# A change to a kernel

A Trainium2 kernel in raw Bass for eight cores. Each change is traced through the code before it is run; then its result is given, and at the end why.

## The inputs

From the reference program:

~~~python
D_MODEL = 1024
BATCH = 8
SEQ = 2048
DEPTH = 2
N_EVEN = (DEPTH + 1) // 2
N_ODD = DEPTH // 2
CONV_DIM = D_MODEL // 2
CONV_WIDTH = 3
HGRN_HEADS = 4
HGRN_EXPAND = 128
HGRN_HEAD_V = (D_MODEL // 2) // HGRN_HEADS
HGRN_KEY_DIM = HGRN_HEADS * HGRN_EXPAND
HGRN_VAL_DIM = HGRN_HEADS * HGRN_HEAD_V
HGRN_CHUNK = 64
EVEN_SPLITS = [CONV_DIM] * 3 + [HGRN_KEY_DIM] * 2 + [HGRN_VAL_DIM] * 2
EVEN_IN = sum(EVEN_SPLITS)
EVEN_MIX = CONV_DIM + HGRN_VAL_DIM
RET_HEADS = 4
RET_HEAD_K = D_MODEL // RET_HEADS
RET_HEAD_V = 2 * RET_HEAD_K
RET_K_DIM = RET_HEADS * RET_HEAD_K
RET_V_DIM = RET_HEADS * RET_HEAD_V
RET_CHUNK = 128
ROPE_BASE = 10000.0
ODD_SPLITS = [RET_K_DIM, RET_K_DIM, RET_V_DIM, RET_V_DIM]
ODD_IN = sum(ODD_SPLITS)
FFN_HIDDEN = -(-(8 * D_MODEL) // (3 * 256)) * 256
EPS = 1e-6
def setup_inputs(seed: int = 0) -> dict:
    key = jax.random.key(seed)
    ks = jax.random.split(key, 16)
    f32 = jnp.float32
    def dense(k, shape, fan_in):
        return jax.random.normal(k, shape, f32) * (fan_in ** -0.5)
    def gain(k, shape):
        return 1.0 + 0.02 * jax.random.normal(k, shape, f32)
    return {
        "x": jax.random.normal(ks[0], (BATCH, SEQ, D_MODEL), f32),
        "positions": jnp.broadcast_to(jnp.arange(SEQ, dtype=jnp.int32), (BATCH, SEQ)),
        "norm_mix_w": gain(ks[1], (DEPTH, D_MODEL)),
        "norm_ffn_w": gain(ks[2], (DEPTH, D_MODEL)),
        "norm_final_w": gain(ks[3], (D_MODEL,)),
        "even_w_in": dense(ks[4], (N_EVEN, D_MODEL, EVEN_IN), D_MODEL),
        "conv_w": dense(ks[5], (N_EVEN, CONV_WIDTH, CONV_DIM), CONV_WIDTH),
        "hgrn_lb_logits": 0.1 * jax.random.normal(ks[6], (N_EVEN + 1, HGRN_KEY_DIM), f32),
        "hgrn_norm_w": gain(ks[7], (N_EVEN, HGRN_VAL_DIM)),
        "even_w_out": dense(ks[8], (N_EVEN, EVEN_MIX, D_MODEL), EVEN_MIX),
        "odd_w_in": dense(ks[9], (N_ODD, D_MODEL, ODD_IN), D_MODEL),
        "ret_norm_w": gain(ks[10], (N_ODD, RET_V_DIM)),
        "odd_w_out": dense(ks[11], (N_ODD, RET_V_DIM, D_MODEL), RET_V_DIM),
        "ffn_w_in": dense(ks[12], (DEPTH, D_MODEL, 2 * FFN_HIDDEN), D_MODEL),
        "ffn_w_out": dense(ks[13], (DEPTH, FFN_HIDDEN, D_MODEL), FFN_HIDDEN),
    }
~~~

## The kernel

This version passes the check below. Parts that the changes do not touch are left out, as marked.

~~~python
import math
import numpy as np
import concourse.bass as bass
import concourse.mybir as mybir
from concourse.bass_utils import run_bass_kernel_spmd
F32 = mybir.dt.float32
BF16 = mybir.dt.bfloat16
I32 = mybir.dt.int32
AF = mybir.ActivationFunctionType
ALU = mybir.AluOpType
D = 1024
KD = 8
FF = 2816
SL = 2048
T = SL // 128
GS = 512
NG = SL // GS
TPG = GS // 128
NJ = 4 * NG
NU = 4 * NG
NT = 4 * T
NR = 4 * NG
EPS = 1e-6
TWO_PI = 2.0 * math.pi
CW1 = 6.28125
CW2 = TWO_PI - CW1
ARENA = 16144
NS = 12
NXN = 3
NOT = 3
HS, HB, LNC = 48, 52, 56
ROPE = 18
EV, F0, RT, F1, FIN = 0, 1, 2, 3, 4
def ffn_groups():
    return [[0, 1], [2, 3, 4], [5, 6, 7], [8, 9, 10]]
def weight_schedule():
    L = []
    def in_tile(tag, name, pieces):
        L.append((tag, "in", name, pieces))
    def out_tile(tag, name, r0):
        L.append((tag, "out", name, r0))
    def half_tile(tag, name, k0, c0):
        L.append((tag, "half", name, (k0, c0)))
    for cp in range(2):
        for nm in "acb":
# ... lines 46 to 54 left out
    def ffn(l):
        for grp in ffn_groups():
            for jp in grp:
                in_tile(("ffg", l, jp), ("ffn_w_in", l), [(jp * 256, 256)])
                in_tile(("ffu", l, jp), ("ffn_w_in", l), [(FF + jp * 256, 256)])
            for jp in grp:
                out_tile(("ffo", l, jp), ("ffn_w_out", l), jp * 256)
# ... lines 62 to 91 left out
class Signal:
    def __init__(self, nc, name, values):
        self.sem = nc.semaphore(name).__enter__()
        self.name = name
        self.n = 0
        self.values = values
    def mark(self, ins, *event, by=1):
        self.n += by
        ins.then_inc(self.sem, by)
        self.values[(self.name,) + event] = self.n
        return self.n
    def at(self, *event):
        return self.values.get((self.name,) + event, 1)
class Banks:
    def __init__(self, nc, values):
        self.ps = [nc.psum_tensor("pm%d" % i, [128, 512], F32).__enter__() for i in range(8)]
        self.full = [Signal(nc, "bank_full%d" % i, values) for i in range(8)]
        self.free = [Signal(nc, "bank_free%d" % i, values) for i in range(8)]
        self.where = {}
    def take(self, pe, bank, *use):
        self.where[use] = bank
        pe.wait_ge(self.free[bank], self.full[bank].n)
        return self.ps[bank]
    def fill(self, ins, *use):
        self.full[self.where[use]].mark(ins, *use)
    def release(self, ins, *use):
        ins.then_inc(self.free[self.where[use]].sem, 1)
    def of(self, *use):
        return self.ps[self.where[use]]
    def filled(self, *use):
        b = self.where[use]
        return self.full[b], self.full[b].at(*use)
    def freed(self, *use):
        b = self.where[use]
        return self.free[b], self.full[b].at(*use)
class Engine:
    def __init__(self, e):
        self.e = e
        self.past = {}
    def wait_ge(self, signal, value):
        if self.past.get(signal.name, 0) < value:
            self.e.wait_ge(signal.sem, value)
            self.past[signal.name] = value
class Norm:
    def __init__(self, p):
        self.p = p
        self.n = 0
    def step(self):
        n = self.n
        self.n += 1
        if n < T:
            yield ("ms", self.p, n)
        if 1 <= n < T + 1:
            yield ("scale", self.p, n - 1)
        if 3 <= n < T + 3:
            yield ("flip", self.p, n - 3)
    def upto(self, t):
        while self.n < t + 4:
            yield from self.step()
def program_steps():
    np0, npf, np1, npg = Norm(EV), Norm(F0), Norm(RT), Norm(F1)
    count = {"gate_up": 0, "rope": 0}
    def gate_up(l, norm, gi, li, jp, ci, g, begin=False):
        yield from norm.upto(g * TPG + TPG - 1)
        yield ("gate_up", l, gi, li * 2 + ci, jp, ci, g, count["gate_up"] % 2)
        count["gate_up"] += 1
        if begin:
            return
        if norm.n < T + 3:
            yield from norm.step()
        elif l == 0:
            yield ("rope", count["rope"])
            count["rope"] += 1
    def norm_step():
        for s in np0.step():
            yield s
            if s[0] == "scale" and s[2] >= 8:
                yield ("load", 1 if s[2] < T - 1 else 2)
    def job(name, j):
        if 0 <= j < NJ:
            yield (name, j)
    yield from np0.upto(TPG - 1)
    for u in range(NU):
        g = u % 8 // 2
        if u < 8:
            while np0.n < g * TPG + TPG + 3:
                yield from norm_step()
            yield from norm_step()
        yield ("conv", u)
        if u == 3:
            yield ("bounds",)
        if u < 7:
            yield from norm_step()
        elif u == 7:
            yield ("used", [(nm, 0) for nm in "acb"])
        elif u % 2 == 0:
            yield from job("prod", u // 2 - 5)
            yield ("proj", u // 2 - 4)
        else:
            yield ("log", u // 2 - 4)
            yield ("exp", u // 2 - 4)
    yield ("conv_end",)
    yield ("used", [(nm, 1) for nm in "acb"])
    yield ("recurrence",)
    for i in range(T + 2):
        j = i + TPG
        yield from job("prod", j - 1)
        if 1 <= i <= T:
            yield ("rec", i - 1)
        yield from job("proj", j)
        if NJ - 4 <= j < NJ:
            yield ("used", [("qf", j % 4)])
        npf_steps = list(npf.step()) if i >= 3 else []
        for s in npf_steps:
            if s[0] != "ms":
                yield s
        if 1 <= i <= T:
            yield ("y", i - 1)
        if i < T:
            yield ("gate", i)
        yield from job("log", j)
        if i < T:
            yield ("V", i)
        if i == T + 1:
            yield ("even_end",)
            for ci in range(2):
                yield from gate_up(0, npf, 0, 0, 0, ci, 0, begin=True)
        if i >= 2:
            yield ("yflip", i - 2)
# ... lines 221 to 249 left out
    def rotary(n):
        r = n + 6
        if r < 4 * NR:
            yield ("rotary", r // 4, r % 4)
            if r % 16 == 15:
                yield ("used", [("rq", r // 16), ("rk", r // 16)])
    def before_retention(t):
        yield from np1.step()
        if 8 <= t < 14:
            yield from rotary(t - 14)
    yield ("ffn", 0)
    yield from ffn(0, npf, before_retention, begun=(0,))
# ... lines 262 to 290 left out
    def final(t):
        yield ("final", t)
    yield ("ffn", 1)
    yield from ffn(1, npg, final, begun=(0,))
    yield ("final", T)
class Arena:
    def __init__(self, t, nelem):
        self.t = t
        self.off = 0
        self.top = nelem
    def reset(self, off=0):
        self.off = off
    def f(self, n):
        o = self.off
        self.off += (n + 15) // 16 * 16
        assert self.off <= self.top, (self.off, self.top)
        return self.t[:, o:o + n]
    def b(self, n):
        return self.f((n + 1) // 2).bitcast(BF16)[:, 0:n]
    def f_top(self, n):
        self.top -= (n + 15) // 16 * 16
        assert self.off <= self.top, (self.off, self.top)
        return self.t[:, self.top:self.top + n]
def emit(values):
    nc = bass.Bass("TRN2", target_bir_lowering=False, dynamic_dma_scratch_size=4096)
    dr = {}
    def din(name, shape, dt=F32):
        dr[name] = nc.dram_tensor(name, shape, dt, kind="ExternalInput").ap()
# ... lines 319 to 332 left out
    out_d = nc.dram_tensor("out", [SL, D], F32, kind="ExternalOutput").ap()
    xv = dr["x"].rearrange("(t p) d -> p t d", p=128)
    ov = out_d.rearrange("(t p) d -> p t d", p=128)
    def sbt(name, shape, dt):
        return nc.sbuf_tensor(name, shape, dt).__enter__()
# ... lines 338 to 352 left out
    nst = sbt("nst", [128, 64], F32)
    AR = Arena(sbt("arena", [128, ARENA], F32), ARENA)
    qs, th, lg, ex = (AR.f(GS) for _ in range(4))
    edge = AR.f(4 * 48).rearrange("p (h c) -> p h c", h=4)
    G = AR.f(4 * T).rearrange("p (h c) -> p h c", h=4)
# ... lines 358 to 372 left out
    for _ in range(2):
# ... lines 374 to 407 left out
    def sig(name):
        return Signal(nc, name, values)
    x_in = [sig("x_in%d" % t) for t in range(T)]
# ... lines 411 to 416 left out
    ident_ok, half_ok, mean_sq, xn_ok = sig("ident_ok"), sig("half_ok"), sig("mean_sq"), sig("xn_ok")
# ... lines 418 to 425 left out
    bk = Banks(nc, values)
    w_done = {}
    order = list(program_steps())
    def slot(tag):
        return windex[tag] % NS
    def w_at(tag):
        return w_in[slot(tag)], 16 * (windex[tag] // NS + 1)
    def w_cols(tag):
        return ring[:, slot(tag), :].rearrange("p (k c) -> p k c", k=8)
    def w_half(tag):
        return ring[:, slot(tag), :].rearrange("p (k c) -> p k c", k=4)
    def w_rows(tag):
        return ring[:, slot(tag), :].rearrange("p (r c) -> p r c", r=2)
    def h_ready(p, t):
        if p == EV:
            return x_in[t], 16
        return bk.freed(*{F0: ("mix_out", t, 1), RT: ("down", 0, 3, t, 1), F1: ("ret_out", NT - T + t, 1), FIN: ("down", 1, 3, t, 1)}[p])
    def xn_ready(p, t):
        return (xn_dve, xn_dve.at(t)) if p == EV and t < TPG else (xn_ok, xn_ok.at(p, t))
    def unit(u):
        return u // 8, u % 8 // 2, u % 2
    def tensor_program(eng):
        pe = Engine(eng)
        rot = {"pm": 0, "flip": 0, "any": 0, "rec": 0, "ret": 0}
        def bank6():
            rot["pm"] += 1
            return (rot["pm"] - 1) % 6
        def bank2():
            rot["flip"] += 1
            return 6 + (rot["flip"] - 1) % 2
        def bank8():
            rot["any"] += 1
            return (rot["any"] - 1) % 8
        def bank7():
            rot["rec"] += 1
            return (rot["rec"] - 1) % 7
        def bank_ret():
            rot["ret"] += 1
            return (0, 1, 5)[(rot["ret"] - 1) % 3]
        def project(out, lhs, rhs, use):
            n = len(lhs)
            for i in range(n):
                mm = eng.matmul(out, lhsT=lhs[i], rhs=rhs[i], start=i == 0, stop=i == n - 1)
            bk.fill(mm, *use)
        def flip(out, src, n, use):
            for k in range(n):
                tr = eng.transpose(out=out[:, k * 128:(k + 1) * 128], in_=src[:, k * 128:(k + 1) * 128], identity=ident[:])
            bk.fill(tr, *use)
        def hn_cols(g):
            return [hnT[:, k, g * GS:(g + 1) * GS] for k in range(KD)]
        def hn_rows(t):
            return [hnT[:, k, t * 128:(t + 1) * 128] for k in range(KD)]
        stage = "even"
        for s in order:
            if s[0] in ("ffn", "recurrence", "retention"):
                stage = s[0]
            elif s[0] == "flip":
                _, p, t = s
                pt = bk.take(pe, {"even": bank8, "recurrence": bank7, "ffn": bank2, "retention": lambda: 6}[stage](), "flip", p, t)
                pe.wait_ge(ident_ok, ident_ok.at())
                pe.wait_ge(*xn_ready(p, t))
                flip(pt[:, :].bitcast(BF16), xn[t % NXN][:], KD, ("flip", p, t))
            elif s[0] == "conv":
                u = s[1]
                cp, g, ci = unit(u)
                pe.wait_ge(*bk.freed("flip", EV, g * TPG + TPG - 1))
                cs = slice(ci * 128, (ci + 1) * 128)
                for nm in "acb":
                    w = w_cols((nm, cp))
                    p = bk.take(pe, bank8(), "conv", nm, u)
                    pe.wait_ge(*w_at((nm, cp)))
                    project(p[:, 0:GS], [w[:, k, cs] for k in range(KD)], hn_cols(g), ("conv", nm, u))
                    w_done[(nm, cp)] = ("conv", nm, u)
            elif s[0] == "proj":
                j = s[1]
                g, hh = j // 4, j % 4
                w = w_cols(("qf", hh))
                pe.wait_ge(*w_at(("qf", hh)))
                pq = bk.take(pe, bank8() if stage == "even" else bank7(), "q", j)
                project(pq[:, 0:GS], [w[:, k, 0:128] for k in range(KD)], hn_cols(g), ("q", j))
                pf = bk.take(pe, bank8() if stage == "even" else bank7(), "f", j)
                project(pf[:, 0:GS], [w[:, k, 128:256] for k in range(KD)], hn_cols(g), ("f", j))
                w_done[("qf", hh)] = ("f", j)
            elif s[0] in ("V", "gate"):
                nm, t = s
                tag = "hi" if nm == "V" else "hg"
                p = bk.take(pe, bank7(), nm, t)
                for i in range(2):
                    pe.wait_ge(*w_at((tag, i)))
                    w_done[(tag, i)] = (nm, t)
                project(p[:, :], hn_rows(t), [w_half((tag, k // 4))[:, k % 4, :] for k in range(KD)], (nm, t))
            elif s[0] == "scores":
                t = s[1]
                g = t // TPG
                b, lo = g % 2, (t % TPG) * 128
                q_, k_ = qt[b], kt[b]
                if t < T - 1:
                    pt = bk.take(pe, bank7(), "k_flip", t)[:, :].bitcast(BF16)
                    pe.wait_ge(kt_ok, kt_ok.at(4 * g + 3))
                    for hh in range(4):
                        tr = eng.transpose(out=pt[:, hh * 128:(hh + 1) * 128], in_=k_[:, hh, lo:lo + 128], identity=ident[:])
                    bk.fill(tr, "k_flip", t)
                pv = bk.take(pe, bank7(), "scores", t)[:, :].rearrange("p (h i) -> p h i", h=4)
                pe.wait_ge(kt_ok, kt_ok.at(4 * g + 3))
                pe.wait_ge(qt_ok, qt_ok.at(4 * g + 3))
# ... lines 531 to 534 left out
            elif s[0] == "rec":
                t = s[1]
                g = t // TPG
                b, sl = g % 2, slice((t % TPG) * 128, (t % TPG + 1) * 128)
                po = bk.take(pe, 7, "o", t)
# ... lines 540 to 563 left out
            elif s[0] == "mix_out":
                _, t, half = s
                p = bk.take(pe, bank7(), "mix_out", t, half)
                pe.wait_ge(*bk.freed("conv", "b", NU - 1))
                for i in range(4):
                    pe.wait_ge(*w_at(("eo", i)))
                    w_done[("eo", i)] = ("mix_out", t, half)
                pe.wait_ge(*bk.freed("yflip", t))
# ... lines 572 to 574 left out
            elif s[0] == "gate_up":
                _, l, gi, c, jp, ci, g, _ = s
                cs = slice(ci * 128, (ci + 1) * 128)
                pe.wait_ge(*bk.freed("flip", F0 if l == 0 else F1, g * TPG + TPG - 1))
                for nm in ("ffg", "ffu"):
                    w = w_cols((nm, l, jp))
                    p = bk.take(pe, bank6(), nm, l, gi, c, g)
                    pe.wait_ge(*w_at((nm, l, jp)))
                    project(p[:, 0:GS], [w[:, k, cs] for k in range(KD)], hn_cols(g), (nm, l, gi, c, g))
                    w_done[(nm, l, jp)] = (nm, l, gi, c, g)
            elif s[0] == "down":
# ... lines 586 to 588 left out
                for half in range(2):
                    p = bk.take(pe, bank6(), "down", l, gi, t, half)
                    for j in range(nk):
                        pe.wait_ge(*bk.freed("ffu", l, gi, j, t // TPG))
                    for jp in grp:
                        pe.wait_ge(*w_at(("ffo", l, jp)))
                        w_done[("ffo", l, jp)] = ("down", l, gi, t, half)
                    project(p[:, :], [aT[:, j, t * 128:(t + 1) * 128] for j in range(nk)],
                            [w_rows(("ffo", l, grp[j // 2]))[:, j % 2, half * 512:(half + 1) * 512] for j in range(nk)],
                            ("down", l, gi, t, half))
            elif s[0] == "rotary":
                _, G_, part = s
                hh, g = G_ // 4, G_ % 4
                tag = ("r" + "qk"[part // 2], hh)
                pe.wait_ge(*bk.freed("flip", RT, g * TPG + TPG - 1))
                p = bk.take(pe, bank6() if stage == "ffn" else bank_ret(), "rotary", G_, part)
                pe.wait_ge(*w_at(tag))
                w = w_cols(tag)[:, :, (part % 2) * 128:(part % 2 + 1) * 128]
                project(p[:, 0:GS], [w[:, k, :] for k in range(KD)], hn_cols(g), ("rotary", G_, part))
                w_done[tag] = ("rotary", G_, part)
            elif s[0] in ("ret_v", "ret_g"):
# ... lines 610 to 612 left out
                p = bk.take(pe, bank_ret(), s[0], n)
                pe.wait_ge(*bk.freed("flip", RT, t))
                for i in range(2):
                    pe.wait_ge(*w_at((nm, hh, i)))
                    w_done[(nm, hh, i)] = (s[0], n)
                project(p[:, :], hn_rows(t), [w_half((nm, hh, k // 4))[:, k % 4, :] for k in range(KD)], (s[0], n))
# ... lines 619 to 646 left out
            elif s[0] == "ret_flip":
                n = s[1]
                pt = bk.take(pe, 6, "ry_flip", n)[:, 0:256].bitcast(BF16)
                pe.wait_ge(ys_ok, ys_ok.at(n))
                flip(pt, y_sb[n % 2], 4, ("ry_flip", n))
            elif s[0] == "ret_out":
                _, n, half = s
                hh = n // T
                p = bk.take(pe, bank_ret(), "ret_out", n, half)
                pe.wait_ge(*bk.freed("ry_flip", n))
                for i in range(2):
                    pe.wait_ge(*w_at(("ro", hh, i)))
                    w_done[("ro", hh, i)] = ("ret_out", n, half)
                project(p[:, :], [yT[n % 2][:, j, :] for j in range(4)],
                        [w_rows(("ro", hh, j // 2))[:, j % 2, half * 512:(half + 1) * 512] for j in range(4)],
                        ("ret_out", n, half))
    def scalar_program(eng):
        act = Engine(eng)
        cpk_in.mark(eng.dma_start(out=cpk[:], in_=dr["c_small"]), by=16)
        ident_in.mark(eng.dma_start(out=ident_f[:], in_=dr["c_ident"]), by=16)
        def last_tap(u):
            cp, g, ci = unit(u)
            act.wait_ge(*bk.freed("conv", "c", u))
            if u >= 2:
                act.wait_ge(*bk.freed("conv", "b", u - 2))
            tap = cvw[:, 8 + 2 * cp + ci:9 + 2 * cp + ci]
            tc_ok.mark(eng.activation(out=tcv[u % 2], in_=ub[ci][g % 2][:, 2:2 + GS], func=AF.Copy, scale=tap), u)
        junk_last = (mean_sq, 0)
        sgt_last = [None, None]
        for s in order:
            if s[0] == "ms" or (s[0] == "final" and s[1] < T):
                p, t = (s[1], s[2]) if s[0] == "ms" else (FIN, s[1])
                act.wait_ge(*h_ready(p, t))
                if p > EV:
                    act.wait_ge(*xn_ready(p - 1, t))
                act.wait_ge(*junk_last)
                sq = eng.activation(out=junk[:], in_=h[:, t, :], func=AF.Square, scale=1.0, accum_out=nst[:, t:t + 1])
                junk_last = mean_sq, mean_sq.mark(sq, p, t)
            elif s[0] == "conv":
                u = s[1]
                cp, g, ci = unit(u)
                if u >= 4:
                    act.wait_ge(*bk.freed("conv", "b", u - 4))
                if g > 0:
                    act.wait_ge(*bk.freed("conv", "c", u - 2))
                    u_edge.mark(eng.activation(out=ub[ci][g % 2][:, 0:2], in_=ub[ci][1 - g % 2][:, GS:GS + 2], func=AF.Copy, scale=1.0), u)
                act.wait_ge(*bk.filled("conv", "a", u))
                cp_ = eng.activation(out=ub[ci][g % 2][:, 2:2 + GS], in_=bk.of("conv", "a", u)[:, 0:GS], func=AF.Copy, scale=1.0)
                bk.release(cp_, "conv", "a", u)
                if u > 0:
                    last_tap(u - 1)
            elif s[0] == "bounds":
                act.wait_ge(lb_dve, lb_dve.at("diff"))
                lb_act.mark(eng.activation(out=small[:, 40:44], in_=small[:, 36:40], func=AF.Sigmoid, scale=1.0), "sig")
                lb_act.mark(eng.activation(out=small[:, 44:48], in_=small[:, 36:40], func=AF.Sigmoid, scale=-1.0), "one_minus")
                act.wait_ge(lb_dve, lb_dve.at("half"))
                lb_act.mark(eng.activation(out=small[:, 56:60], in_=small[:, 48:52], func=AF.Ln, scale=1.0), "ln")
            elif s[0] == "conv_end":
                last_tap(NU - 1)
            elif s[0] == "proj":
                j = s[1]
                act.wait_ge(*bk.filled("q", j))
                if j >= 1:
                    act.wait_ge(qt_ok, qt_ok.at(j - 1))
                bk.release(eng.activation(out=qs, in_=bk.of("q", j)[:, 0:GS], func=AF.Silu, scale=1.0), "q", j)
                act.wait_ge(*bk.filled("f", j))
                if j >= 1:
                    act.wait_ge(kt_ok, kt_ok.at(j - 1))
                bk.release(eng.activation(out=th, in_=bk.of("f", j)[:, 0:GS], func=AF.Tanh, scale=0.5), "f", j)
            elif s[0] == "log":
                j = s[1]
# ... lines 718 to 720 left out
                act.wait_ge(*bk.freed("f", j))
                ln = eng.activation(out=lg, in_=th, func=AF.Ln, scale=small[:, HS + hh:HS + hh + 1], bias=small[:, HB + hh:HB + hh + 1])
                lg_ok.mark(ln, j)
            elif s[0] == "exp":
                j = s[1]
                g, hh = j // 4, j % 4
                act.wait_ge(ex_ok, ex_ok.at(j))
                act.wait_ge(act_step, act_step.mark(eng.activation(out=lg, in_=ex, func=AF.Exp, scale=-1.0)))
                up = eng.activation(out=ex, in_=ex, func=AF.Exp, scale=1.0, bias=small[:, LNC + hh:LNC + hh + 1])
                exp_ok.mark(up, j)
                g1 = G[:, hh, 4 * g:4 * g + 4]
                act.wait_ge(gsum_ok, gsum_ok.at(j))
                gexp_ok.mark(eng.activation(out=g1, in_=g1, func=AF.Exp, scale=1.0), j)
            elif s[0] == "V":
                t = s[1]
                act.wait_ge(*bk.filled("V", t))
                if t == 0:
                    act.wait_ge(*bk.freed("conv", "b", NU - 1))
                bk.release(eng.activation(out=V_c[t % 2], in_=bk.of("V", t)[:, :], func=AF.Copy, scale=1.0), "V", t)
            elif s[0] == "gate":
# ... lines 741 to 759 left out
            elif s[0] == "gate_up":
# ... lines 761 to 766 left out
                sgt_last[i2] = ("ffu", l, gi, c, g)
            elif s[0] == "rope" and s[1] < 4 * ROPE and s[1] % ROPE in (11, 17):
                n = s[1]
                cb = n // ROPE
                act.wait_ge(rope_dve, rope_dve.at(n - 1))
                to = (sinT if n % ROPE == 11 else cosT)[:, cb * 512:(cb + 1) * 512]
                rope_sin.mark(eng.activation(out=to, in_=xn[0][:].bitcast(F32), func=AF.Sin, scale=1.0), n)
            elif s[0] == "ret_v":
                n = s[1]
                act.wait_ge(*bk.filled("ret_v", n))
                bk.release(eng.activation(out=V_sb[n % 2], in_=bk.of("ret_v", n)[:, :], func=AF.Copy, scale=1.0), "ret_v", n)
            elif s[0] == "ret_flip":
                n = s[1]
                act.wait_ge(*bk.filled("ry_flip", n))
                pt = bk.of("ry_flip", n)[:, 0:256].bitcast(BF16)
                cp = eng.activation(out=yT[n % 2], in_=pt.rearrange("p (j c) -> p j c", j=4), func=AF.Copy, scale=1.0)
                bk.release(cp, "ry_flip", n)
            elif s[0] == "ret_norm":
                n = s[1]
                bn = bnst[n % 2]
                act.wait_ge(*bk.filled("r_o", n))
                act.wait_ge(rstd_ok, rstd_ok.at(n))
                if n > 0:
                    act.wait_ge(ys_ok, ys_ok.at(n - 1))
                yy = eng.activation(out=y1, in_=bk.of("r_o", n)[:, :], func=AF.Identity, scale=bn[:, 11:12], bias=bn[:, 12:13])
                bk.release(yy, "r_o", n)
            elif s[0] == "ret_g":
                n = s[1]
                act.wait_ge(*bk.filled("ret_g", n))
                if n >= 2:
                    act.wait_ge(ys_ok, ys_ok.at(n - 2))
                bk.release(eng.activation(out=gsb[n % 2], in_=bk.of("ret_g", n)[:, :], func=AF.Silu, scale=1.0), "ret_g", n)
    def vector_program(eng):
        dve = Engine(eng)
        def h_add(t, half, *use):
            dve.wait_ge(*bk.filled(*use))
            hs = h[:, t, half * 512:(half + 1) * 512]
            bk.release(eng.tensor_tensor(out=hs, in0=bk.of(*use)[:, :], in1=hs, op=ALU.add), *use)
        dve.wait_ge(ident_in, 16)
        ident_ok.mark(eng.tensor_copy(out=ident[:], in_=ident_f[:]))
        dve.wait_ge(cpk_in, 16)
        lb_dve.mark(eng.tensor_tensor(out=small[:, 36:40], in0=lbl[:, 0:4], in1=lbl[:, 4:8], op=ALU.subtract), "diff")
        half_ok.mark(eng.memset(nst[:, 62:63], -0.5))
        dve_step.mark(eng.memset(edge[:, :, 0:1], 0.0))
        for ci in range(2):
            dve_step.mark(eng.memset(ub[ci][0][:, 0:2], 0.0), "ub")
        def other_taps(u):
            cp, g, ci = unit(u)
            cc = 2 * cp + ci
            src, tc_ = ub[ci][g % 2], tcv[u % 2]
            dve.wait_ge(tc_ok, tc_ok.at(u))
            if g > 0:
                dve.wait_ge(u_edge, u_edge.at(u))
            dve_step.mark(eng.scalar_tensor_tensor(out=tc_, in0=src[:, 1:1 + GS], scalar=cvw[:, 4 + cc:5 + cc], in1=tc_, op0=ALU.mult, op1=ALU.add))
            dve.wait_ge(dve_step, dve_step.n)
            dve_step.mark(eng.scalar_tensor_tensor(out=tc_, in0=src[:, 0:GS], scalar=cvw[:, cc:cc + 1], in1=tc_, op0=ALU.mult, op1=ALU.add))
            dve.wait_ge(dve_step, dve_step.n)
            dve.wait_ge(*bk.filled("conv", "b", u))
            mx = eng.tensor_tensor(out=mixc[:, cc, g * GS:(g + 1) * GS], in0=bk.of("conv", "b", u)[:, 0:GS], in1=tc_, op=ALU.mult)
            bk.release(mx, "conv", "b", u)
        for s in order:
            if s[0] == "flip":
                _, p, t = s
                dve.wait_ge(*bk.filled("flip", p, t))
                pt = bk.of("flip", p, t)[:, :].bitcast(BF16).rearrange("p (k c) -> p k c", k=KD)
                to = eng.tensor_tensor(out=hnT[:, :, t * 128:(t + 1) * 128], in0=pt, in1=nw[p].unsqueeze(2).to_broadcast([128, KD, 128]),
                                       op=ALU.mult)
                bk.release(to, "flip", p, t)
            elif s[0] == "scale" and s[1] == EV and s[2] < TPG:
                _, p, t = s
                dve.wait_ge(root_ok, root_ok.at(t))
                if t >= NXN:
                    dve.wait_ge(*bk.filled("flip", p, t - NXN))
                xn_dve.mark(eng.tensor_scalar(out=xn[t % NXN][:], in0=h[:, t, :], scalar1=nst[:, 32 + t:33 + t], scalar2=None, op0=ALU.mult), t)
            elif s[0] == "conv":
                u = s[1]
                cp, g, ci = unit(u)
                src = ub[ci][g % 2]
                if cp == 1 and g == 0:
                    dve.wait_ge(*bk.freed("conv", "b", u - 4))
                    dve_step.mark(eng.memset(src[:, 0:2], 0.0))
                dve.wait_ge(*bk.filled("conv", "c", u))
                dve.wait_ge(*bk.freed("conv", "a", u))
                uc = eng.tensor_tensor(out=src[:, 2:2 + GS], in0=bk.of("conv", "c", u)[:, 0:GS], in1=src[:, 2:2 + GS], op=ALU.mult)
                bk.release(uc, "conv", "c", u)
                if cp == 1 and g == 0:
                    dve.wait_ge(dve_step, dve_step.n)
                if u > 0:
                    other_taps(u - 1)
            elif s[0] == "bounds":
                dve.wait_ge(lb_act, lb_act.at("one_minus"))
                lb_dve.mark(eng.tensor_scalar(out=small[:, 48:52], in0=small[:, 44:48], scalar1=0.5, scalar2=None, op0=ALU.mult), "half")
                dve.wait_ge(lb_dve, lb_dve.at("half"))
                lb_dve.mark(eng.tensor_tensor(out=small[:, 52:56], in0=small[:, 40:44], in1=small[:, 48:52], op=ALU.add), "bias")
            elif s[0] == "conv_end":
                other_taps(NU - 1)
            elif s[0] == "log":
                j = s[1]
                g, hh = j // 4, j % 4
                dve.wait_ge(smask_in, 16)
                dve.wait_ge(lg_ok, lg_ok.at(j))
                if j >= 1:
                    dve.wait_ge(qt_ok, qt_ok.at(j - 1))
                dve_step.mark(eng.tensor_tensor_scan(out=ex, data0=smask[:, 0:GS], data1=lg, initial=0.0, op0=ALU.mult, op1=ALU.add))
                dve.wait_ge(dve_step, dve_step.n)
                edge_ok.mark(eng.tensor_copy(out=edge[:, hh, 8 * g + 1:8 * g + 9], in_=ex.rearrange("p (c j) -> p c j", j=64)[:, :, 63]), j)
                e2 = edge[:, hh, 8 * g:8 * g + 8].rearrange("p (c two) -> p c two", two=2)
# ... lines 874 to 882 left out
            elif s[0] == "recurrence":
                dve.wait_ge(*bk.freed("conv", "b", NU - 1))
                for i in range(2):
                    zero_ok.mark(eng.memset(sTc[i][64:128, :, 0:64], 0.0))
# ... lines 887 to 899 left out
            elif s[0] == "rec" and s[1] < T - 1:
                t = s[1]
                pk = bk.of("kv", t)
                dve.wait_ge(*bk.filled("kv", t))
                dve.wait_ge(gexp_ok, gexp_ok.at(4 * (t // TPG) + 3))
                if t > 0:
                    dve.wait_ge(st_ok, st_ok.at(t))
# ... lines 907 to 977 left out
            elif s[0] == "rotary":
# ... lines 979 to 985 left out
                if part % 2 == 0:
                    if G_ > 0 or part > 0:
                        dve.wait_ge(rot_ok, rot_ok.at(G_ if part else G_ - 1, 0 if part else 1, 1))
                    eng.tensor_tensor(out=tt[0], in0=p[:, :], in1=cosT[:, al], op=ALU.mult)
                    bk.release(eng.tensor_tensor(out=tt[2], in0=p[:, :], in1=sinT[:, al], op=ALU.mult), "rotary", G_, part)
# ... lines 991 to 1004 left out
            elif s[0] == "ret_mix":
# ... lines 1006 to 1017 left out
                if t < T - 1:
                    for a in range(2):
                        dve.wait_ge(*bk.filled("r_kv", n, a))
                        pkv = bk.of("r_kv", n, a)
                        if t == 0:
                            if hh > 0:
                                dve.wait_ge(stb_ok, stb_ok.at(n - 2))
                            up = eng.tensor_copy(out=Ur[:, a, :], in_=pkv[:, :])
                        else:
                            dve.wait_ge(*bk.freed("r_kv", n - 1, a))
                            dve.wait_ge(stb_ok, stb_ok.at(n - 1))
                            up = eng.scalar_tensor_tensor(out=Ur[:, a, :], in0=Ur[:, a, :], scalar=gC, in1=pkv[:, :], op0=ALU.mult, op1=ALU.add)
                        bk.release(up, "r_kv", n, a)
            elif s[0] == "ret_out":
# ... lines 1032 to 1034 left out
                h_add(n % T, half, "ret_out", n, half)
            elif s[0] == "final" and s[1] >= 1:
                u = s[1] - 1
                dve.wait_ge(fw_in, 16)
                dve.wait_ge(rs_ok, rs_ok.at(u))
                if u >= NOT:
                    dve.wait_ge(out_done[u % NOT], 16 * (u // NOT))
                ot_ok.mark(eng.scalar_tensor_tensor(out=ot[u % NOT], in0=h[:, u, :], scalar=nst[:, 32 + u:33 + u], in1=fw, op0=ALU.mult, op1=ALU.mult), u)
    def pool_program(eng):
        pool = Engine(eng)
        issued, used = 0, set()
        def load_weights(issued, limit):
            while issued < limit and (issued < NS or issued - NS in used):
                if issued >= NS:
                    pool.wait_ge(*bk.filled(*w_done[wlist[issued - NS][0]]))
                w_in[issued % NS].mark(eng.dma_start(out=ring[:, issued % NS, :], in_=dr["wtiles"][issued]), by=16)
                issued += 1
            return issued
        def root(p, t):
            pool.wait_ge(half_ok, half_ok.at())
            pool.wait_ge(mean_sq, mean_sq.at(p, t))
            pool_step.mark(eng.tensor_scalar(out=nst[:, 16 + t:17 + t], in0=nst[:, t:t + 1], scalar1=1.0 / D, scalar2=EPS, op0=ALU.mult, op1=ALU.add))
            pool.wait_ge(pool_step, pool_step.n)
            return eng.tensor_tensor(out=nst[:, 32 + t:33 + t], in0=nst[:, 16 + t:17 + t], in1=nst[:, 62:63], op=ALU.pow)
        issued = load_weights(issued, 3)
        for s in order:
            if s[0] == "load":
                issued = load_weights(issued, issued + s[1])
            elif s[0] == "used":
                used |= {windex[tag] for tag in s[1]}
                issued = load_weights(issued, len(wlist))
            elif s[0] == "scale" and s[1] == EV and s[2] < TPG:
                root_ok.mark(root(EV, s[2]), s[2])
            elif s[0] == "scale":
                _, p, t = s
                pool_step.mark(root(p, t))
                pool.wait_ge(pool_step, pool_step.n)
                if t >= NXN:
                    pool.wait_ge(*bk.filled("flip", p, t - NXN))
                elif p > EV:
                    pool.wait_ge(*bk.filled("flip", p - 1, T - NXN + (t - T) % NXN))
                if p == RT and t < 2:
                    pool.wait_ge(rope_sin, rope_sin.at(4 * ROPE - 1))
                xn_ok.mark(eng.tensor_scalar(out=xn[t % NXN][:], in0=h[:, t, :], scalar1=nst[:, 32 + t:33 + t], scalar2=1.0, op0=ALU.mult, op1=ALU.mult), p, t)
            elif s[0] == "final" and s[1] >= 1:
                rs_ok.mark(root(FIN, s[1] - 1), s[1] - 1)
            elif s[0] == "log":
# ... lines 1082 to 1084 left out
                mid = edge[:, hh, 8 * g + 1:8 * g + 9].rearrange("p (c two) -> p c two", two=2)[:, :, 0:1]
                pool.wait_ge(edge_ok, edge_ok.at(j))
                ex_ok.mark(eng.tensor_tensor(out=first, in0=first, in1=mid.to_broadcast([128, TPG, 64]), op=ALU.subtract), j)
            elif s[0] == "prod":
                j = s[1]
                g, hh = j // 4, j % 4
                if g >= 2:
                    pool.wait_ge(*bk.filled("o", 4 * g - 5))
                pool.wait_ge(exp_ok, exp_ok.at(j))
                qt_ok.mark(eng.tensor_tensor(out=qt[g % 2][:, hh, :], in0=qs, in1=ex, op=ALU.mult), j)
            elif s[0] == "recurrence":
                pool.wait_ge(gwn_in, 16)
                gwn_ok.mark(eng.tensor_scalar(out=gwn, in0=gwn, scalar1=-1.0, scalar2=1.0, op0=ALU.mult, op1=ALU.mult))
            elif s[0] == "gate":
                t = s[1]
                pool.wait_ge(gwn_ok, gwn_ok.at())
                pool.wait_ge(*bk.freed("gate", t))
                gate_ok.mark(eng.tensor_tensor(out=gate[t % 2], in0=gate[t % 2], in1=gwn, op=ALU.mult), t)
            elif s[0] == "rec":
                t = s[1]
                hs = hst[t % 2]
                pool.wait_ge(head_sq, head_sq.at(t, 3))
                pool_step.mark(eng.tensor_scalar(out=hs[:, 4:8], in0=hs[:, 0:4], scalar1=1.0 / 128, scalar2=EPS, op0=ALU.mult, op1=ALU.add))
                pool.wait_ge(pool_step, pool_step.n)
                head_rs.mark(eng.tensor_tensor(out=hs[:, 8:12], in0=hs[:, 4:8], in1=nst[:, 62:63].to_broadcast([128, 4]), op=ALU.pow), t)
                if t < T - 1:
                    n = t + 1
                    pool.wait_ge(*bk.freed("kv", t))
                    pool.wait_ge(gexp_ok, gexp_ok.at(4 * (n // TPG) + 3))
                    st_ok.mark(eng.tensor_tensor(out=st4[n % 2], in0=U4[:, :, :], in1=G[:, :, n:n + 1].to_broadcast([128, 4, 128]), op=ALU.mult), n)
            elif s[0] == "rotary" and s[2] % 2 == 1:
                _, G_, part = s
                dst = (qT if part == 1 else kT)[G_ % 3]
                if G_ >= 3:
                    pool.wait_ge(*bk.filled("r_o", 4 * G_ - 9))
                pool.wait_ge(rot_in, rot_in.at(G_, part // 2))
                rot_ok.mark(eng.tensor_tensor(out=dst[:, 0, :], in0=tt[0], in1=tt[1], op=ALU.subtract), G_, part // 2, 0)
                pool.wait_ge(*bk.freed("rotary", G_, part))
                rot_ok.mark(eng.tensor_tensor(out=dst[:, 1, :], in0=tt[2], in1=tt[3], op=ALU.add), G_, part // 2, 1)
            elif s[0] == "ret_mix":
# ... lines 1125 to 1127 left out
                bn = bnst[n % 2]
                pool.wait_ge(var_ok, var_ok.at(n))
                pool_step.mark(eng.tensor_tensor(out=bn[:, 11:12], in0=bn[:, 10:11], in1=nst[:, 62:63], op=ALU.pow))
                pool.wait_ge(pool_step, pool_step.n)
                rstd_ok.mark(eng.tensor_scalar(out=bn[:, 12:13], in0=bn[:, 8:9], scalar1=bn[:, 11:12], scalar2=-1.0, op0=ALU.mult, op1=ALU.mult), n)
                if t < T - 1:
                    pool.wait_ge(*bk.freed("r_kv", n, 1))
                    stb_ok.mark(eng.tensor_scalar(out=stb[n % 2], in0=Ur[:, :, :], scalar1=gC, scalar2=1.0, op0=ALU.mult, op1=ALU.mult), n)
            elif s[0] == "ret_norm":
                n = s[1]
                pool.wait_ge(*bk.freed("r_o", n))
                pool.wait_ge(gs_ok, gs_ok.at(n))
                if n >= 2:
                    pool.wait_ge(*bk.filled("ry_flip", n - 2))
                ys_ok.mark(eng.tensor_tensor(out=y_sb[n % 2], in0=y1, in1=gsb[n % 2], op=ALU.mult), n)
            elif s[0] == "ret_g":
                n = s[1]
                pool.wait_ge(rnw_in[n // T % 2], 16 * (n // T // 2 + 1))
                pool.wait_ge(*bk.freed("ret_g", n))
                gs_ok.mark(eng.tensor_tensor(out=gsb[n % 2], in0=gsb[n % 2], in1=rnw[n // T % 2], op=ALU.mult), n)
    def sync_program(eng):
        sp = Engine(eng)
        for t in range(T):
            x_in[t].mark(eng.dma_start(out=h[:, t, :], in_=xv[:, t, :]), by=16)
        cmask_in.mark(eng.dma_start(out=cmask[:], in_=dr["c_mask"]), by=16)
        smask_in.mark(eng.dma_start(out=smask[:], in_=dr["c_smask"]), by=16)
        gwn_in.mark(eng.dma_start(out=gwn, in_=dr["hgrn_norm_w"].partition_broadcast(128)), by=16)
        for cb in range(4):
            if cb == 0:
                sp.wait_ge(*bk.freed("flip", F0, T - 1))
            else:
                sp.wait_ge(rope_sin, rope_sin.at(cb * ROPE - 1))
            pos_in.mark(eng.dma_start(out=xn[1][:].bitcast(I32), in_=dr["positions"][:, cb * 512:(cb + 1) * 512].partition_broadcast(128)), by=16)
        rmask_in.mark(eng.dma_start(out=smask[:], in_=dr["c_rmask"]), by=16)
        rvec_in.mark(eng.dma_start(out=rvec[:, 0:12], in_=dr["c_rvec"]), by=16)
        for hh in range(4):
            if hh == 1:
                sp.wait_ge(*bk.freed("down", 0, 3, T - 1, 1))
            elif hh > 1:
                sp.wait_ge(gs_ok, gs_ok.at((hh - 1) * T - 1))
            rnw_in[hh % 2].mark(eng.dma_start(out=rnw[hh % 2], in_=dr["ret_norm_w"][:, hh * 512:(hh + 1) * 512].partition_broadcast(128)), by=16)
        sp.wait_ge(*bk.freed("rotary", NR - 1, 3))
        fw_in.mark(eng.dma_start(out=fw, in_=dr["norm_final_w"].partition_broadcast(128)), by=16)
        for t in range(T):
            sp.wait_ge(ot_ok, ot_ok.at(t))
            out_done[t % NOT].mark(eng.dma_start(out=ov[:, t, :], in_=ot[t % NOT]), by=16)
        for i in range(NOT):
            sp.wait_ge(out_done[i], out_done[i].n)
    with nc.Block() as block:
        block.tensor(tensor_program)
# ... lines 1178 to 1182 left out
def build_program():
    values = {}
    emit(values)
    return emit(values)
# ... lines 1187 to 1205 left out
def small_pack(inputs):
    f = lambda a: np.asarray(a, np.float32)
    res = np.zeros((128, 64), np.float32)
    res[:, 0:16] = f(inputs["norm_mix_w"]).reshape(2, KD, 128).transpose(2, 0, 1).reshape(128, 16)
    res[:, 16:32] = f(inputs["norm_ffn_w"]).reshape(2, KD, 128).transpose(2, 0, 1).reshape(128, 16)
    res[:, 32:44] = f(inputs["conv_w"])[0].reshape(3, 4, 128).transpose(2, 0, 1).reshape(128, 12)
    res[:, 44:52] = f(inputs["hgrn_lb_logits"]).reshape(2, 4, 128).transpose(2, 0, 1).reshape(128, 8)
    res[:, 52] = (10000.0 ** (-np.arange(128, dtype=np.float64) / 128)).astype(np.float32)
    return res
# ... lines 1215 to 1233 left out
_CACHE = {}
def kernel(**inputs):
    x = np.asarray(inputs["x"])
    B, SL, _ = x.shape
    if SL not in _CACHE:
        _CACHE[SL] = build_program()
    nc = _CACHE[SL]
    maps = make_in_maps(inputs, B, SL)
    res = run_bass_kernel_spmd(nc, maps, core_ids=list(range(B)))
    return np.stack([np.asarray(r["out"]) for r in res.results], axis=0).astype(np.float32)
~~~

## The check

Each version is built for the chip and then run in the instruction-level simulator with its race detector on. The run must end, and the outputs must be finite and agree with the reference within bounds. A version can fail by a data race, a semaphore race, a deadlock, NaN or inf, wrong values, a read of memory that it has not written, or a refusal by the build. The simulator fills memory that was never written with NaN and refuses most reads of bytes that still belong to an earlier tile.

## Change 1, to the kernel above

~~~diff
--- before.py
+++ after.py
@@ -133,23 +133,24 @@
             self.e.wait_ge(signal.sem, value)
             self.past[signal.name] = value
 class Norm:
-    def __init__(self, p):
+    def __init__(self, p, scale_lag=1, flip_lag=3):
         self.p = p
         self.n = 0
+        self.scale_lag, self.flip_lag = scale_lag, flip_lag
     def step(self):
         n = self.n
         self.n += 1
         if n < T:
             yield ("ms", self.p, n)
-        if 1 <= n < T + 1:
-            yield ("scale", self.p, n - 1)
-        if 3 <= n < T + 3:
-            yield ("flip", self.p, n - 3)
+        if 0 <= n - self.scale_lag < T:
+            yield ("scale", self.p, n - self.scale_lag)
+        if 0 <= n - self.flip_lag < T:
+            yield ("flip", self.p, n - self.flip_lag)
     def upto(self, t):
-        while self.n < t + 4:
+        while self.n < t + self.flip_lag + 1:
             yield from self.step()
 def program_steps():
-    np0, npf, np1, npg = Norm(EV), Norm(F0), Norm(RT), Norm(F1)
+    np0, npf, np1, npg = Norm(EV, 0, 1), Norm(F0), Norm(RT), Norm(F1)
     count = {"gate_up": 0, "rope": 0}
     def gate_up(l, norm, gi, li, jp, ci, g, begin=False):
         yield from norm.upto(g * TPG + TPG - 1)
@@ -173,21 +174,21 @@
     yield from np0.upto(TPG - 1)
     for u in range(NU):
         g = u % 8 // 2
-        if u < 8:
-            while np0.n < g * TPG + TPG + 3:
-                yield from norm_step()
+        if 2 <= u < 6:
+            yield from norm_step()
             yield from norm_step()
         yield ("conv", u)
         if u == 3:
             yield ("bounds",)
-        if u < 7:
-            yield from norm_step()
+        if u < 2:
+            for _ in range(2 * u + 1):
+                yield from norm_step()
         elif u == 7:
             yield ("used", [(nm, 0) for nm in "acb"])
-        elif u % 2 == 0:
+        elif u >= 8 and u % 2 == 0:
             yield from job("prod", u // 2 - 5)
             yield ("proj", u // 2 - 4)
-        else:
+        elif u >= 8:
             yield ("log", u // 2 - 4)
             yield ("exp", u // 2 - 4)
     yield ("conv_end",)
@@ -489,13 +490,14 @@
                 u = s[1]
                 cp, g, ci = unit(u)
                 pe.wait_ge(*bk.freed("flip", EV, g * TPG + TPG - 1))
-                cs = slice(ci * 128, (ci + 1) * 128)
                 for nm in "acb":
                     w = w_cols((nm, cp))
-                    p = bk.take(pe, bank8(), "conv", nm, u)
-                    pe.wait_ge(*w_at((nm, cp)))
-                    project(p[:, 0:GS], [w[:, k, cs] for k in range(KD)], hn_cols(g), ("conv", nm, u))
-                    w_done[(nm, cp)] = ("conv", nm, u)
+                    for v in {0: (0, 1), 1: ()}.get(u, (u,)):
+                        cs = slice((v % 2) * 128, (v % 2 + 1) * 128)
+                        p = bk.take(pe, bank8(), "conv", nm, v)
+                        pe.wait_ge(*w_at((nm, cp)))
+                        project(p[:, 0:GS], [w[:, k, cs] for k in range(KD)], hn_cols(g), ("conv", nm, v))
+                        w_done[(nm, cp)] = ("conv", nm, v)
             elif s[0] == "proj":
                 j = s[1]
                 g, hh = j // 4, j % 4
@@ -685,6 +687,8 @@
             elif s[0] == "conv":
                 u = s[1]
                 cp, g, ci = unit(u)
+                if u > 0:
+                    last_tap(u - 1)
                 if u >= 4:
                     act.wait_ge(*bk.freed("conv", "b", u - 4))
                 if g > 0:
@@ -693,8 +697,6 @@
                 act.wait_ge(*bk.filled("conv", "a", u))
                 cp_ = eng.activation(out=ub[ci][g % 2][:, 2:2 + GS], in_=bk.of("conv", "a", u)[:, 0:GS], func=AF.Copy, scale=1.0)
                 bk.release(cp_, "conv", "a", u)
-                if u > 0:
-                    last_tap(u - 1)
             elif s[0] == "bounds":
                 act.wait_ge(lb_dve, lb_dve.at("diff"))
                 lb_act.mark(eng.activation(out=small[:, 40:44], in_=small[:, 36:40], func=AF.Sigmoid, scale=1.0), "sig")
@@ -802,11 +804,11 @@
             dve.wait_ge(*bk.filled(*use))
             hs = h[:, t, half * 512:(half + 1) * 512]
             bk.release(eng.tensor_tensor(out=hs, in0=bk.of(*use)[:, :], in1=hs, op=ALU.add), *use)
+        half_ok.mark(eng.memset(nst[:, 62:63], -0.5))
         dve.wait_ge(ident_in, 16)
         ident_ok.mark(eng.tensor_copy(out=ident[:], in_=ident_f[:]))
         dve.wait_ge(cpk_in, 16)
         lb_dve.mark(eng.tensor_tensor(out=small[:, 36:40], in0=lbl[:, 0:4], in1=lbl[:, 4:8], op=ALU.subtract), "diff")
-        half_ok.mark(eng.memset(nst[:, 62:63], -0.5))
         dve_step.mark(eng.memset(edge[:, :, 0:1], 0.0))
         for ci in range(2):
             dve_step.mark(eng.memset(ub[ci][0][:, 0:2], 0.0), "ub")
@@ -842,6 +844,8 @@
                 u = s[1]
                 cp, g, ci = unit(u)
                 src = ub[ci][g % 2]
+                if u > 0:
+                    other_taps(u - 1)
                 if cp == 1 and g == 0:
                     dve.wait_ge(*bk.freed("conv", "b", u - 4))
                     dve_step.mark(eng.memset(src[:, 0:2], 0.0))
@@ -851,8 +855,6 @@
                 bk.release(uc, "conv", "c", u)
                 if cp == 1 and g == 0:
                     dve.wait_ge(dve_step, dve_step.n)
-                if u > 0:
-                    other_taps(u - 1)
             elif s[0] == "bounds":
                 dve.wait_ge(lb_act, lb_act.at("one_minus"))
                 lb_dve.mark(eng.tensor_scalar(out=small[:, 48:52], in0=small[:, 44:48], scalar1=0.5, scalar2=None, op0=ALU.mult), "half")
@@ -1056,6 +1058,7 @@
             pool_step.mark(eng.tensor_scalar(out=nst[:, 16 + t:17 + t], in0=nst[:, t:t + 1], scalar1=1.0 / D, scalar2=EPS, op0=ALU.mult, op1=ALU.add))
             pool.wait_ge(pool_step, pool_step.n)
             return eng.tensor_tensor(out=nst[:, 32 + t:33 + t], in0=nst[:, 16 + t:17 + t], in1=nst[:, 62:63], op=ALU.pow)
+        pool.wait_ge(x_in[1], 16)
         issued = load_weights(issued, 3)
         for s in order:
             if s[0] == "load":
@@ -1148,6 +1151,8 @@
     def sync_program(eng):
         sp = Engine(eng)
         for t in range(T):
+            if t == TPG:
+                sp.wait_ge(*w_at(("a", 0)))
             x_in[t].mark(eng.dma_start(out=h[:, t, :], in_=xv[:, t, :]), by=16)
         cmask_in.mark(eng.dma_start(out=cmask[:], in_=dr["c_mask"]), by=16)
         smask_in.mark(eng.dma_start(out=smask[:], in_=dr["c_smask"]), by=16)
~~~

### Trace

1. Hunks in order.
 - `Norm` gains `scale_lag`, `flip_lag`; only `np0` uses (0, 1). This moves the `ms`/`scale`/`flip` order for EV (xn slots, nst columns, bank8 rotation).
 - The `u` loop of `program_steps` places norm steps and `load` steps anew.
 - PE `conv`: step 0 projects units 0 and 1, step 1 projects nothing; the bank order changes.
 - ACT `conv`: `last_tap(u - 1)` moves ahead of the edge and the copy (tcv, ub, tc_ok).
 - DVE: the `half_ok` memset moves first; `other_taps(u - 1)` moves ahead of the multiply.
 - Pool waits for x_in[1] before the first three weight loads.
 - SP waits for w_in[0] before x tile 4.

2. Are all EV steps still emitted? Step n gives ms n, scale n, flip n-1. `upto(3)` runs while n < 5: n = 0..4, so flips 0..3. After u=0 comes n=5 (flip 4); after u=1, n=6,7,8 (flips 5-7). Before u=2: n=9,10 (flips 8, 9); before u=3: 11,12 (10, 11); before u=4: 13,14 (12, 13); before u=5: 15,16 (14, 15). That is 17 steps with 16 ms, 16 scales and 16 flips. `conv` waits for `freed("flip", EV, g * TPG + TPG - 1)`: conv 0 needs flip 3, conv 2 needs 7, conv 4 needs 11, conv 6 needs 15. Each is earlier in PE order, so `where` has its key. The other norms keep lags 1 and 3, and `t + 3 + 1` equals the old bound.

3. Do the loads still fill the ring? Scales 8..15 all come through `norm_step`: seven loads of 1 and one of 2, nine in all, plus 3 gives 12 = NS. The `used` step at u=7 stays. The two `elif u >= 8` branches give proj at u = 8, 10, 12, 14 and log/exp at the odd units, as before; u = 2..6 fall to no branch, where the old code gave nothing but norm steps.

4. Does the xn ring stay safe? In DVE order: scale 0, scale 1, flip 0, scale 2, flip 1, scale 3, which waits for `filled("flip", p, 0)`. PE's flip 0 needs only scale 0. Pool scale 4 waits for flip 1 filled, scale 8 for flip 5, scale 15 for flip 12; each lies two flips behind the flip emitted in the same step. PE's flip waits for `xn_ready`. No circle is found here.

5. Can the new conv order starve bank8? Takes by number: f0-f3 in banks 0-3, a0 4, a1 5, c0 6, c1 7, b0 0, b1 1, f4 2, f5 3, f6 4, f7 5, f8 6, f9 7, a2 0, c2 1, b2 2.
 - f6 needs a0, released by ACT at conv 0. f7 needs a1, released by ACT at conv 1, whose leading `last_tap(0)` needs only `freed("conv", "c", 0)`, from DVE's conv 0.
 - f9 needs c1, from DVE's conv 1. DVE reaches it after flip 4, which PE filled earlier, and after `other_taps(0)`, which needs tc_ok(0) and b0, both available.
 - a2 needs b0, from DVE's conv 1. c2 needs b1: released by `other_taps(1)`, which now opens DVE's conv 2, ahead of the wait for c2. It needs tc_ok(1), which opens ACT's conv 2 and needs only c1 freed. The suspected circle (c2 waits for b1, which sits behind c2) therefore does not exist in this order.

6. Middle and last trips. f10 3, f11 4, a3 5, c3 6, b3 7, f12 0 (a2), f13 1 (c2), a4 2 (b2, freed at DVE conv 3), c4 3, b4 4, f14 5 (a3), f15 6 (c3), a5 7 (b3, conv 4), c5 0, b5 1, a6 2 (a4), c6 3, b6 4 (b4, conv 5), a7 5, c7 6, b7 7 (a5), a8 0 (c5), c8 1 (b5, conv 6), b8 2, q0 3 (c6), f0 4 (b6, conv 7), a9 5, c9 6, b9 7 (b7, conv 8). From there two units and one proj take exactly eight banks: b10 needs b8 (DVE conv 9), q1 needs q0 from ACT's proj 0. Every release lies in a step that needs no later PE fill.

7. Does moving `last_tap` break tcv or ub? tcv[u % 2] is rewritten after `freed("conv", "b", u - 2)`. It reads ub after `freed("conv", "c", u)`, so the multiply is complete. The copy for u waits for b of u-4, which follows DVE's last reads of that buffer (same ci, g-2). The edge waits for c of u-2, which produced columns GS:GS+2. All these waits travel with the moved lines.

8. Does DVE keep its read-after-write waits? The Trainium skill's Vector engine page warns that DRAIN does not make a same-engine read after a write safe. `other_taps(u)` reads what the multiply wrote; its tc_ok(u) comes through ACT's wait on c freed, which is that multiply's completion. The initial memset of ub[ci][0][:, 0:2] is covered by the same chain, being earlier on the in-order queue. At u=8 and 9 the memset of `src[:, 0:2]` waits for b of u-4 and is followed by `dve.wait_ge(dve_step, dve_step.n)` before any reader. The two tap updates of tc_ keep their own waits.

9. Is unit 1 computed correctly by PE? v=1 uses `v % 2` = 1, columns 128:256, and group 0; the key is ("conv", nm, 1). `w_done` ends at v=7 for cp 0 and v=15 for cp 1, as the pool's refill wait expects.

10. Can SP and Pool lock each other? Pool waits for x_in[1]; SP issues that at t=1, before its own wait at t=4. Pool then loads weights without any other wait, w_in[0] reaches 16, and SP goes on. ACT's ms 4 only stalls until then. Any order among DMAs is taken from their semaphores alone, as the DMA page asks.

11. Could the SP wait on w_in[0] be met by another increment? The second increment of slot 0 follows `filled` of conv a 7, which needs flip 15, xn 15, mean_sq 15 and x_in[15], issued by SP after its wait. The order closes. x_in[1] has a single increment.

12. `half_ok` moved first: the column nst[:, 62:63] is still written before pool's `half_ok` wait; the ident and cpk waits are unchanged. ms writes other nst columns. Some lines of program_steps and the buffer placements are left out; the printed hunks leave the end-of-phase events on conv b 15 as they were.

13. Weighing: no fault was found. The riskiest new access is PE's take of bank 1 for c2 while b1 occupies it; it is closed by `other_taps(u - 1)` standing ahead of DVE's wait for c, with `last_tap(u - 1)` first on ACT. The forecast is that the version passes.

Verdict before the run: it passes the check (chance of passing: 92 in 100).

### Result

The version passed the check. It also gave the right result on a Trainium2 chip.

## Why change 1 passed

A near version deadlocked:

~~~text
DeadlockException: Deadlock detected!
simulate(): machine quiescent with 5 timeline(s) still parked — deadlock:
  Core 0: PE waits for ACT, ACT waits for PE.
  Core 0: PE is stuck at I-206 (EventSemaphore, just before kernel.py:469): bank_free1 (Sem189) is 1 and must be >= 2. ACT I-11296 (Activation, kernel.py:717) would add 1, but comes 152 instructions after I-11144, where ACT is stuck; 238 more instructions would add to it.
  Core 0: ACT is stuck at I-11144 (EventSemaphore, just before kernel.py:696): bank_full5 (Sem185) is 2 and must be >= 3. PE I-251 (Matmult, kernel.py:469) would add 1, but comes 45 instructions after I-206, where PE is stuck; 235 more instructions would add to it.
[cut]
~~~

From that version to this one:

~~~diff
--- before.py
+++ after.py
@@ -688,4 +688,6 @@
                 u = s[1]
                 cp, g, ci = unit(u)
+                if u > 0:
+                    last_tap(u - 1)
                 if u >= 4:
                     act.wait_ge(*bk.freed("conv", "b", u - 4))
@@ -696,6 +698,4 @@
                 cp_ = eng.activation(out=ub[ci][g % 2][:, 2:2 + GS], in_=bk.of("conv", "a", u)[:, 0:GS], func=AF.Copy, scale=1.0)
                 bk.release(cp_, "conv", "a", u)
-                if u > 0:
-                    last_tap(u - 1)
             elif s[0] == "bounds":
                 act.wait_ge(lb_dve, lb_dve.at("diff"))
@@ -845,4 +845,6 @@
                 cp, g, ci = unit(u)
                 src = ub[ci][g % 2]
+                if u > 0:
+                    other_taps(u - 1)
                 if cp == 1 and g == 0:
                     dve.wait_ge(*bk.freed("conv", "b", u - 4))
@@ -854,6 +856,4 @@
                 if cp == 1 and g == 0:
                     dve.wait_ge(dve_step, dve_step.n)
-                if u > 0:
-                    other_taps(u - 1)
             elif s[0] == "bounds":
                 dve.wait_ge(lb_act, lb_act.at("one_minus"))
~~~

The riskiest place is PE's take for conv "c" of unit 2. Step 0 now projects units 0 and 1 together, so "b" of unit 1 lands in bank 1, eight takes before "c" of unit 2 wants bank 1 again. `take` waits until bank 1's free count equals its fills: flip 1 and "b" 1, so 2. The second release is DVE's `mx` in `other_taps(1)`. This version places that call ahead of `dve.wait_ge(*bk.filled("conv", "c", u))`. Its `tc_ok` for unit 1 needs only "c" of unit 1 freed, so nothing waits on a later PE fill.

In the near version the call stood behind that wait. DVE waited for "c" 2 and PE for "b" 1. The message fits: PE at I-206 has bank_free1 at 1, needing 2; ACT at I-11144 has bank_full5 at 2 (a1, f7) and waits for a3, which follows on PE. The message pairs PE with ACT, and I-11296 is only a later incrementer; the missing release is DVE's for "b" 1, which it does not name: bank 1 was filled by flip 1 and "b" 1, flip 1 was freed before conv 0 could start, and only `mx` in `other_taps` releases a "b" bank.

In the passing kernel one unit was projected per step, and "a" of unit 2 was the first to reclaim a "b" bank, that of unit 0, freed in DVE's conv 1. The deciding rule, that in-order queues must not wait on each other's later instructions, comes from the code and message.

The trace in hindsight. The forecast was right. Step 5 decided it: it asked whether c2 waits for b1 behind c2 and closed this with `other_taps(1)` opening DVE's conv 2. Step 6 carried the count on; its bank list, recounted through b9 in bank 7, holds. One sentence of step 7 overstates: only the two waits inside `last_tap` move, while the waits of the copy and the edge stay with their own lines, which did not move; its conclusion stands. Step 11 rests on the left-out tile list for ("a", 0) being in slot 0, and step 12 left buffer placements and parts of program_steps open. The result settles those for this run. That moving only the DVE call would suffice was not run.

To carry over. When a change projects two units ahead on an in-order engine, recount the bank rotation and check that each bank a take reclaims is released on its consumer's queue before that consumer waits for the take's own fill.
